# A change to a kernel

A Trainium2 kernel in raw Bass. Each change is traced through the code before it is run; then its result is given, and at the end why.

## The inputs

From the reference program:

~~~python
D_MODEL = 1024
BATCH = 1
SEQ = 256
DEPTH = 1
MEM_LEN = 256
HEAD_DIM = 64
MIX_WIDTH = D_MODEL
DA_WIDTH = MIX_WIDTH // 2
SB_WIDTH = MIX_WIDTH - DA_WIDTH
DA_HEADS = DA_WIDTH // (2 * HEAD_DIM)
DA_V = 2 * HEAD_DIM
SB_HEADS = SB_WIDTH // HEAD_DIM
DA_Q_COLS = DA_HEADS * 2 * HEAD_DIM
DA_K_COLS = DA_HEADS * 2 * HEAD_DIM
DA_V_COLS = DA_HEADS * DA_V
SB_COLS = SB_HEADS * HEAD_DIM
IN_COLS = DA_Q_COLS + DA_K_COLS + DA_V_COLS + 3 * SB_COLS
ROT_DIM = HEAD_DIM // 4
ROPE_THETA = 500000.0
X_HEADS = 4
X_HEAD_DIM = D_MODEL // X_HEADS
D_FF = 4 * D_MODEL
Q_BLOCK = 128
EPS = 1e-6
ROPE_THETA_2 = 10000.0
NORM_EPS = 1e-6
NEG = -1e30
NSA_HEADS = 12
NSA_KV_GROUPS = 3
NSA_HPG = NSA_HEADS // NSA_KV_GROUPS
CMP_BLOCK = 32
CMP_STRIDE = 16
CMP_HIDDEN = 256
SLC_BLOCK = 64
SLC_TOPK = 16
WIN_SIZE = 512
SLC_Q_BLOCK = 64
WIN_Q_BLOCK = 128
DIL_PAIRS = ((128, 1), (512, 4), (2048, 16))
DIL_GROUPS = len(DIL_PAIRS)
DIL_HPG = 4
DIL_HEADS = DIL_GROUPS * DIL_HPG
def setup_inputs(seed=0):
    out = dict(first_inputs(seed))
    for name, value in second_inputs(seed + 1).items():
        if name != "x":
            out[name + "_2"] = value
    return out
def setup_inputs(seed=0):
    import zlib
    import numpy as np
    out = dict(_drawn_inputs(seed))
    spreads = {}
    factors = {'lambda_k1': 3.127,
     'lambda_q2': 3.306,
     'g_subln': 4.834,
     'g_cross': 8.0,
     'g_mem': 8.0,
     'g_mlp': 3.211,
     'norm1_g_2': 7.557,
     'q_norm_a_2': 8.0,
     'k_norm_cmp_2': 8.0,
     'k_norm_slc_2': 8.0,
     'k_norm_win_2': 8.0,
     'cmp_k_pos_2': 5.913,
     'q_norm_b_2': 8.0,
     'k_norm_b_2': 8.0,
     'norm2_g_2': 8.825,
     'cmp_v_pos_2': 6.064}
    for name, (base, spread) in spreads.items():
        noise = np.random.default_rng([zlib.crc32(name.encode()), seed]).standard_normal(out[name].shape)
        drawn = base * np.exp(spread * noise) if base else spread * noise
        out[name] = __import__('jax').numpy.asarray(drawn.astype(out[name].dtype))
    for name, factor in factors.items():
        out[name] = (out[name] * factor).astype(out[name].dtype)
    return out
~~~

## The kernel

This version passes the check below. Parts that the changes do not touch are left out, as marked.

~~~python
import math
from contextlib import ExitStack
import numpy as np
import concourse.bass as bass
from concourse import mybir
D = 1024
S = 256
P = 128
NT = S // P
KT = D // P
HD = 64
EPS = 1e-6
# ... lines 13 to 16 left out
QA, KC, VC, KS, VS, KW, VW, GA, QB, KB, VB, GM = (
# ... lines 18 to 20 left out
C_ID, C_TRI, C_ONE = 0, 128, 256
# ... lines 22 to 26 left out
C_CAUS, C_STR, C_DIL = 644, 772, 900
# ... lines 28 to 49 left out
    for g, (win, dil) in enumerate(DIL):
# ... lines 51 to 56 left out
def build(nc, a, out):
    f32, f32r, bf16, i32 = (mybir.dt.float32, mybir.dt.float32r, mybir.dt.bfloat16, mybir.dt.int32)
    ALU, ACT, AX = mybir.AluOpType, mybir.ActivationFunctionType, mybir.AxisListType
    ctx = ExitStack()
    with ctx:
        def sb(name, shape, dt=f32):
            return ctx.enter_context(nc.sbuf_tensor(name, shape, dt))
        def sem(name):
            return ctx.enter_context(nc.semaphore(name))
# ... lines 66 to 70 left out
        xn = sb("xn", [P, NT, D])
# ... lines 72 to 75 left out
        AR = sb("arena", [P, 16712])
        ST = sb("small", [P, 1710])
        posi = sb("posi", [P, NT], i32)
        PS = ctx.enter_context(nc.psum_tensor("ps", [P, 4096], f32))
# ... lines 80 to 84 left out
        def bank(b, n=1):
            return PS[:, 512 * b:512 * (b + n)]
        ident = cst[:, C_ID:C_ID + P]
        tri = cst[:, C_TRI:C_TRI + P]
        negones = cst[:, C_ONE:C_ONE + P]
        identb = mbf[:, 0:P]
        def maskb(col, n):
            return mbf[:, P + col - C_SMALL:P + col - C_SMALL + n]
        u_qa, u_ka, u_va, u_vs = (AR[:, 1024 * i:1024 * i + 1024].rearrange("p (t c) -> p t c", t=NT)
                                  for i in range(4))
        qaT, kaT, qsT, ksT = (AR[:, 4096 + 1024 * i:5120 + 1024 * i] for i in range(4))
        kmT = AR[:, 8192:10240]
        vm = AR[:, 10240:12288].rearrange("p (t c) -> p t c", t=NT)
        memx = vm
        pr1 = [AR[:, 12288 + 512 * i:12800 + 512 * i] for i in range(4)]
        sbz = [AR[:, 0:768], AR[:, 14336:15104]]
        sba = [AR[:, 768:1536], AR[:, 15104:15872]]
# ... lines 102 to 104 left out
        u2 = AR[:, 0:2 * GM].rearrange("p (t c) -> p t c", t=NT)
# ... lines 106 to 115 left out
        pr2 = [AR[:, 14664 + 512 * i:15176 + 512 * i] for i in range(4)]
# ... lines 117 to 129 left out
        den, nmx = small(160), small(160)
        coef = small(4)
# ... lines 132 to 135 left out
        nlam = small(1)
# ... lines 137 to 173 left out
        evac_done = sem("evac_done")
# ... lines 175 to 186 left out
        sc_done = sem("sc_done")
        mx_done = sem("mx_done")
# ... lines 189 to 192 left out
        post_done = sem("post_done")
        sub_sq, sub_y0 = sem("sub_sq"), sem("sub_y0")
        z_done, z_ln = sem("z_done"), sem("z_ln")
        z_sp, z_cum, z_at, z_pv = sem("z_sp"), sem("z_cum"), sem("z_at"), sem("z_pv")
# ... lines 197 to 212 left out
        row_step = sem("row_step")
# ... lines 214 to 216 left out
        strips, halves = [], []
# ... lines 218 to 222 left out
        def row_strip(parts, x, k0, first=False, last=False, mode="acc"):
# ... lines 224 to 251 left out
        IN2 = len(strips)
# ... lines 253 to 270 left out
        W1_PARTS = [(kT.rearrange("p (k n) -> p k n", n=256), "cmp_k_w1_2", 8, 6),
# ... lines 272 to 275 left out
                    (xn[:, 1, 512:1024].rearrange("p (k n) -> p k n", n=256), "cmp_v_w1_2", 14, 2)]
        half_of = {}
        for n, (_, _, s) in enumerate(halves):
            if s is not None:
                half_of.setdefault(s, []).append(n)
        W1_AT = (half_of[IN2 + 2][1], half_of[IN2 + 3][0], half_of[IN2 + 3][1])
# ... lines 282 to 288 stand in the diff
                continue
            else:
                banks = [0, 1, 2, 3]
            d["need_evac"] = max(pair_user[b] for b in banks)
            if d["mode"] in ("tok", "T") or d["last"]:
                evacs += 1
                d["evac"] = evacs
# ... lines 296 to 303 left out
            return base + (0 if j == 0 else 2 * j - 1)
        def down_strip(base, j):
            return base + (15 if j == 7 else 2 * j + 2)
        units = []
# ... lines 308 to 321 stand in the diff
                segs = []
                for hh in (2 * pair, 2 * pair + 1):
# ... lines 324 to 337 stand in the diff
                    g = hh // 4
# ... lines 339 to 371 stand in the diff
        def gain_src(g):
            v = a[NORMS[g]]
            v = v if len(v.shape) == 1 else v[0]
# ... lines 375 to 379 left out
        def _(sp):
            sp.dma_start(h[:, :, :], a["x"].rearrange("o (t p) d -> p (o t) d", p=P)).then_inc(x_loaded, 16)
            sp.dma_start(gbuf[0][:, :], gain_src(0)).then_inc(gain_loaded[0], 16)
            sp.dma_start(cst[:, :], a["cst"][:, 0:C_SMALL]).then_inc(cst_loaded, 16)
# ... lines 384 to 396 left out
            for n, (src, size, s) in enumerate(halves):
                if n in W1_AT:
                    sp.wait_ge(norm_used, 4)
                    sp.wait_ge(tb_done, 32)
                    for dst, kv, k0, nk in W1_PARTS[2 * W1_AT.index(n):2 * W1_AT.index(n) + 2]:
                        src1 = a[kv][0].rearrange("(k p) n -> p k n", p=P)[:, k0:k0 + nk, :]
                        sp.dma_start(dst, src1).then_inc(w1_loaded, 16)
                if n in gains_at:
                    g = gains_at[n]
                    sp.wait_ge(norm_used, g - 1)
                    if g == 6:
                        sp.wait_ge(gates_in, 2)
                    sp.dma_start(gbuf[g % 2][:, :], gain_src(g)).then_inc(gain_loaded[g], 16)
                if n >= 3:
                    if n - 3 < 2:
                        sp.wait_ge(lo_first, n - 2)
                    if n - 3 == 0:
                        sp.wait_ge(lo_done, 1)
                    elif n - 3 == 1:
                        pass
                    elif n - 3 == RAW_W1:
                        sp.wait_ge(raw_used, 1)
                    else:
                        sp.wait_ge(lo_done, los(n - 3))
                dst = RAW[n % 3][:, 0:size].rearrange("p (k n) -> p k n", k=src.shape[1])
                sp.dma_start(dst, src).then_inc(raw_loaded[n % 3], 16)
                if n == 3:
                    sp.dma_start(memx, a["mem"].rearrange("o (t p) d -> p (o t) d", p=P)).then_inc(mem_loaded, 16)
                    sp.dma_start(gbuf[1][:, :], gain_src(1)).then_inc(gain_loaded[1], 16)
                if n == 4:
                    sp.dma_start(AR[:, 0:C_ALL - C_SMALL], a["cst"][:, C_SMALL:C_ALL]).then_inc(msk_loaded, 16)
                with nc.allow_non_contiguous_dma(reason="one position per partition"):
                    for small_dst, small_src in misc[6 * (n - 5):6 * (n - 4)] if 5 <= n <= 7 else []:
                        sp.dma_start(small_dst, small_src).then_inc(misc_loaded, 16)
            for b in range(4):
                t, c = b // 2, slice(512 * (b % 2), 512 * (b % 2) + 512)
                sp.wait_ge(res_done, b + 1)
                sp.dma_start(out[0, P * t:P * t + P, c], h[:, t, c]).then_inc(out_stored, 16)
            sp.wait_ge(out_stored, 64)
        @block.gpsimd
        def _(pool):
            for s in range(NS):
                if s == IN2 + 13:
                    pool.wait_ge(dl_weights, 1)
                    for t in range(NT):
# ... lines 442 to 446 left out
                        G.tensor_tensor(u2[:, t, 512:768], u2[:, t, 512:768], u2[:, t, 768:1024],
                                        ALU.add).then_inc(pool_step, 1)
                        pool.wait_ge(pool_step, 2 * t + 2)
                        G.tensor_tensor(xn[:, t, 768:1024], u2[:, t, 512:768], u2[:, t, 1024:1280],
                                        ALU.add).then_inc(dl_mixed, 1)
# ... lines 452 to 463 left out
        def _(act):
            chain = [0]
            def link(ins):
                chain[0] += 1
                ins.then_inc(act_step, 1)
                act.wait_ge(act_step, chain[0])
            def norm_stats(i, src):
# ... lines 471 to 473 left out
                for t in range(NT):
                    link(nc.scalar.activation(xn[:, t, :] if i == 1 else junk, src[:, t, :], ACT.Square,
                                              accum_out=ss_n[:, 2 * i + t:2 * i + t + 1]))
                c = slice(2 * i, 2 * i + 2)
                link(nc.scalar.activation(nr_n[:, c], ss_n[:, c], ACT.Ln, scale=1.0 / D, bias=eps))
                nc.scalar.activation(y0_n[:, c], nr_n[:, c], ACT.Exp, scale=-0.5).then_inc(norm_sq, 1)
# ... lines 480 to 505 left out
            def exps(n):
                u = units[n]
                dn, nm = den_of(n)
                act.wait_ge(mx_done, n + 1)
# ... lines 510 to 519 stand in the diff
            nc.scalar.activation(lame[:, 0:1], eps, ACT.Copy)
            fill_hi()
            hi(0)
            hi(1)
# ... lines 524 to 534 left out
            nc.scalar.activation(lame, lams, ACT.Exp).then_inc(lam_exp, 1)
# ... lines 536 to 545 left out
            for half in range(2):
                if half == 0:
                    hi(9, 0)
                js = (2 * half, 2 * half + 1)
                for j in js:
# ... lines 551 to 557 stand in the diff
                    nc.scalar.activation(sbz[j % 2], sbz[j % 2], ACT.Ln, bias=1.0).then_inc(z_ln, 1)
                if half == 0:
                    act.wait_ge(sub_sq, 1)
                    link(nc.scalar.activation(y0_s, ss_s, ACT.Ln, scale=1.0 / P, bias=eps))
                    nc.scalar.activation(y0_s, y0_s, ACT.Exp, scale=-0.5).then_inc(sub_y0, 1)
                    hi(9, 1)
                for j in (2 * half, 2 * half + 1):
# ... lines 565 to 571 stand in the diff
            fill_hi()
            hi(13)
            act.wait_ge(src_ready, 1)
            norm_stats(2, h)
            hi(14)
            hi(15)
            for n in range(U_X, U_A):
# ... lines 579 to 603 left out
            def head_stats(i, col, heads):
# ... lines 605 to 607 left out
                nc.scalar.activation(v, u2[:, :, col:col + 64 * heads], ACT.Square).then_inc(hn_sq, 1)
# ... lines 609 to 611 left out
                nc.scalar.activation(y0_h[:, 0:m], y0_h[:, 0:m], ACT.Exp, scale=-0.5).then_inc(hn_y0, 1)
            hi(IN2 + 3)
            act.wait_ge(evac_done, strips[IN2 + 1]["evac"])
# ... lines 615 to 617 left out
            act.wait_ge(evac_done, strips[IN2 + 3]["evac"])
# ... lines 619 to 622 left out
            nc.scalar.activation(sgn, sgn, ACT.Exp, scale=-1.0).then_inc(sg_exp, 1)
            act.wait_ge(ge_arg, 1)
            nc.scalar.activation(hu, hu, ACT.Exp).then_inc(ge_exp, 1)
# ... lines 626 to 628 left out
            nc.scalar.activation(y0_h[0:15, 0:3], y0_h[0:15, 0:3], ACT.Exp, scale=-0.5).then_inc(kc_y0, 1)
            act.wait_ge(evac_done, strips[IN2 + 5]["evac"])
            head_stats(3, QB, 12)
            hi(IN2 + 8)
            act.wait_ge(evac_done, strips[IN2 + 6]["evac"])
# ... lines 634 to 636 left out
            nc.scalar.activation(scb[:, :], scb[:, :], ACT.Exp).then_inc(cs_exp, 1)
# ... lines 638 to 667 left out
        def _(dve):
# ... lines 669 to 672 left out
            def link(ins):
                chain[0] += 1
                ins.then_inc(dve_step, 1)
                dve.wait_ge(dve_step, chain[0])
# ... lines 677 to 724 left out
            def evac(s, dst, scale=None, rows=None, rb=False):
# ... lines 726 to 765 left out
            def broadcast_rstd(i, dst):
# ... lines 767 to 772 left out
                V.tensor_scalar(rB, dst[:, 0:S], -1.0, None, ALU.mult).then_inc(rb_taken, 1)
# ... lines 774 to 778 left out
            for b in range(4):
                t, c = b // 2, slice(512 * (b % 2), 512 * (b % 2) + 512)
                V.tensor_tensor(xn[:, t, c], h[:, t, c], gbuf[0][:, c], ALU.mult).then_inc(xn_ready, 1)
# ... lines 782 to 789 left out
            V.tensor_copy(identb, ident).then_inc(masks_ready, 1)
# ... lines 791 to 812 left out
            V.tensor_reduce(lams, lamp.rearrange("p (a c) -> p a c", a=2), AX.X, ALU.add).then_inc(lam_arg, 1)
            def rope1(u):
# ... lines 815 to 817 left out
                sc = scs.rearrange("p (s t f) -> p s t f", s=2, t=NT)
# ... lines 819 to 825 left out
                V.tensor_tensor(x2, tmp[2], tmp[3], ALU.add).then_inc(qk_ready, 1)
# ... lines 827 to 838 left out
            evac(4, ksT, 1.0, rb=True)
            evac(5, u_vs, rows=rstd_n[:, 0:2])
            def unit_loop(n0, n1, post, hook):
                for i in range(n0, n1 + 2):
# ... lines 843 to 850 stand in the diff
                            dve.wait_ge(pv_done, i - 2)
                        V.tensor_copy(units[i - 1]["pr"][2 + (i - 1) % 2], bank(6)).then_inc(pt_done, 1)
                    if i - 2 >= n0:
                        dve.wait_ge(pv_done, i - 1)
                        post(i - 2, units[i - 2])
                    hook(i)
# ... lines 857 to 875 stand in the diff
            dve.wait_ge(tb_done, 8)
            link(V.tensor_scalar(gsub, gsub, 1.0 - LAM_INIT, None, ALU.mult))
            dve.wait_ge(lam_exp, 1)
            link(V.tensor_tensor(nlam, lame[:, 1:2], lame[:, 0:1], ALU.subtract))
            link(V.tensor_scalar(nlam, nlam, -LAM_INIT, None, ALU.add))
            unit_loop(0, U_X, post_diff, hook_diff)
            def sub_norm():
                ya = xn[:, :, 0:512]
                link(V.tensor_tensor(sq1.rearrange("p (t c) -> p t c", t=NT), ya, ya, ALU.mult))
                V.tensor_reduce(ss_s, sq1.rearrange("p (s c) -> p s c", c=P), AX.X, ALU.add).then_inc(sub_sq, 1)
# ... lines 886 to 888 left out
                rv = rs_s.rearrange("p (t h) -> p t h", t=NT)
                link(V.tensor_tensor(yv, yv, bc(rv.unsqueeze(3), [P, NT, 4, P]), ALU.mult))
                link(V.tensor_tensor(yv, yv, bc(gsub.unsqueeze(1).unsqueeze(1), [P, NT, 4, P]), ALU.mult))
# ... lines 892 to 898 stand in the diff
                evac(8 + half, vm[:, :, 512 * half:512 * half + 512])
            dve.wait_ge(z_pv, 4)
            for t in range(NT):
                V.tensor_copy(xn[:, t, 512:1024], bank(2 + t)).then_inc(xn_ready, 2)
# ... lines 903 to 906 left out
            row_scale(2)
            broadcast_rstd(2, bank(7))
            evac(12, qxT[:, 0:1024], 0.0625, rb=True)
# ... lines 910 to 916 stand in the diff
                dve.wait_ge(post_done, n + 1)
                signal(xn_ready, 1)
            unit_loop(U_X, U_A, post_cross, lambda i: None)
# ... lines 920 to 925 left out
            def activate(j, done, a0, abuf, i=None):
# ... lines 927 to 929 left out
                V.scalar_tensor_tensor(act_q.rearrange("p (c u) -> p c u", u=S),
                                       bank(4 + 2 * (j % 2), 2).rearrange("p (c u) -> p c u", u=S), 0.0,
                                       bc(rB.unsqueeze(1), [P, 4, S]), ALU.max, ALU.mult).then_inc(up_evac, 1)
# ... lines 933 to 963 left out
            def head_norm(i, col, heads, gain, outs):
# ... lines 965 to 979 left out
                V.tensor_reduce(ss_h[:, 0:2 * heads], sqb[:, 0:n].rearrange("p (s c) -> p s c", c=HD),
                                AX.X, ALU.add).then_inc(hn_ss, 1)
# ... lines 982 to 1052 left out
            V.tensor_reduce(ss_h[0:15, 0:3], kt_.rearrange("p (g c) -> p g c", g=3), AX.X, ALU.add).then_inc(kc_ss, 1)
# ... lines 1054 to 1089 left out
            V.tensor_tensor(s3, s3, bc(smax.unsqueeze(2), [P, 24, CMP_N]), ALU.subtract).then_inc(cs_arg, 1)
# ... lines 1091 to 1094 left out
            g4 = sgn.rearrange("p (t m b) -> p t m b", t=NT, b=3)
# ... lines 1096 to 1098 left out
            V.tensor_tensor(pc.rearrange("p (s c) -> p s c", c=32)[:, :, 0:15], s3,
                            bc(cden.unsqueeze(2), [P, 24, CMP_N]), ALU.mult).then_inc(pc_ready, 1)
# ... lines 1101 to 1104 left out
            for b in range(3):
# ... lines 1106 to 1108 left out
                else:
                    dve.wait_ge(tb_done, tb[0] + 1)
                    src = bank(4 + tb[0] % 4)
                    link(V.tensor_copy(xn[:, t, c:768], src[:, 0:768 - c]))
                    V.tensor_copy(xn[:, t + 1, 0:c + 512 - 768], src[:, 768 - c:512]).then_inc(tb_evac, 1)
                    tb[0] += 1
                    dve.wait_ge(tb_evac, tb[0])
            for b in range(3):
                tb_take(lambda src: V.tensor_scalar(qbT[:, 512 * b:512 * b + 512], src, 0.125, None, ALU.mult))
            for b in range(3):
# ... lines 1119 to 1142 stand in the diff
                dve.wait_ge(strip_done, s + 1)
                src = bank(strips[s]["pair"], 2).rearrange("p (t c) -> p t c", t=NT)
                V.tensor_tensor(u2[:, :, gate_cols[g]:gate_cols[g] + 512], src,
                                bc(r45.unsqueeze(2), [P, NT, 512]), ALU.mult).then_inc(evac_done, 1)
                dve.wait_ge(evac_done, strips[s]["evac"])
                signal(gates_in, 1)
            lse = dl[1].rearrange("p (t g i) -> p t g i", t=NT, g=3)
            d8v = [x.rearrange("p (t i) -> p t i", t=NT) for x in d8]
            def dilation_lse():
                dve.wait_ge(post_done, U_N)
                signal(dl_den, 1)
                link(V.reciprocal(dl[2], dil_den))
            def dilation_max():
                dve.wait_ge(dl_ln, 1)
                link(V.tensor_tensor(dl[1], dl[0], dil_nm, ALU.subtract))
                link(V.tensor_reduce(d8v[0], lse.rearrange("p t g i -> p t i g"), AX.X, ALU.max))
                V.tensor_tensor(lse, lse, bc(d8v[0].unsqueeze(2), [P, NT, 3, 4]), ALU.subtract).then_inc(dl_arg, 1)
            def dilation_weights():
                dve.wait_ge(dl_exp, 1)
                link(V.tensor_reduce(d8v[1], lse.rearrange("p t g i -> p t i g"), AX.X, ALU.add))
                link(V.reciprocal(d8[2], d8[1]))
# ... lines 1164 to 1171 stand in the diff
                    dilation_max()
                if i == U_N + 6:
                    dilation_weights()
                    signal(dl_weights, 1)
# ... lines 1176 to 1184 left out
            for b in range(4):
# ... lines 1186 to 1191 left out
                V.tensor_tensor(xn[:, t, c], xn[:, t, c], gb, ALU.add).then_inc(xn_ready, 1)
# ... lines 1193 to 1201 left out
        def _(pe):
            T = nc.tensor
# ... lines 1204 to 1207 left out
            row_n = [0]
            bcasts = [0]
            def switch_rows(last):
                row_n[0] += 1
                last.then_inc(row_step, 1)
                pe.wait_ge(row_step, row_n[0])
# ... lines 1214 to 1224 left out
            def strip(s, first=0, last=None, fill_waits={}, i=None):
# ... lines 1226 to 1244 left out
                b0 = 4 + 2 * (d["j"] % 2) if m == "up" else d.get("pair", 0)
# ... lines 1246 to 1285 left out
            def fill(k, posts={}):
                for b in range(4):
                    if b in posts:
                        pe.wait_ge(post_done, posts[b])
# ... lines 1290 to 1297 left out
            def broadcast_rstd(dst):
                bcasts[0] += 1
                pe.wait_ge(diag_ready, 2 * bcasts[0])
                T.matmul(dst[:, 0:S], negones, diag, start=True, stop=True).then_inc(rb_done, 1)
            def head_T(src, n_pairs):
                for b in range(n_pairs // 2):
                    dst = tb_bank()
                    for q in range(4):
                        pair, t = 2 * b + q // 2, q % 2
                        last = T.transpose(dst[:, P * q:P * q + P], src(pair, t), ident)
                    last.then_inc(tb_done, 1)
            def unit_loop(n0, n1, hook):
                for i in range(n0, n1 + 2):
                    if i < n1:
# ... lines 1312 to 1335 stand in the diff
                            pe.wait_ge(pt_done, i - 1)
                        for q in range(4):
                            last = T.transpose(bank(6)[:, P * q:P * q + P],
                                               units[i - 1]["pr"][(i - 1) % 2][:, P * q:P * q + P], ident)
                        last.then_inc(tr_done, 1)
                    if i - 2 >= n0:
# ... lines 1342 to 1344 left out
                        if n >= 1:
                            pe.wait_ge(post_done, n)
# ... lines 1347 to 1354 left out
            def row_strips(s):
                strip(s, fill_waits={0: tb[0] - 3, 8: tb[0] - 1})
# ... lines 1357 to 1372 left out
            strip(0, fill_waits={0: tb[0] - 2, 8: tb[0]})
# ... lines 1374 to 1380 left out
            for u in (u_qa, u_ka):
                head_T(lambda pair, t: u[:, t, P * pair:P * pair + P], 4)
            strip(4)
            strip(5)
            pe.wait_ge(masks_ready, 2)
# ... lines 1386 to 1418 stand in the diff
                pe.wait_ge(z_at, j + 1)
# ... lines 1420 to 1429 stand in the diff
            for half in range(2):
                z_scores(2 * half)
                z_scores(2 * half + 1)
                strip(8 + half, 0, 12)
                z_sums(2 * half)
                z_sums(2 * half + 1)
                strip(8 + half, 12)
                pe.wait_ge(evac_done, strips[7]["evac"])
# ... lines 1438 to 1446 left out
            pe.wait_ge(evac_done, strips[13]["evac"])
# ... lines 1448 to 1455 left out
            strip(IN2, fill_waits={0: tb[0] - 2, 8: tb[0]})
# ... lines 1457 to 1460 left out
            T.transpose(dst[:, 0:32], vecs[0:32, :], ident[0:32, 0:32]).then_inc(tb_done, 1)
# ... lines 1462 to 1527 left out
            for row in range(4):
                if row:
                    switch_rows(last)
                for b, dst in enumerate(dsts):
                    for q in (row, row + 4):
                        t, hh = divmod(8 * b + q, 12)
# ... lines 1534 to 1537 left out
                    if row == 3:
                        last.then_inc(tb_done, 1)
            pe.wait_ge(hn_done, 4)
            head_T(lambda pair, t: u2[:, t, QB + P * pair:QB + P * pair + P], 6)
            strip(IN2 + 10)
            pe.wait_ge(hn_done, 5)
# ... lines 1544 to 1552 stand in the diff
            row_strips(IN2 + 13)
            fill(8)
            row_strips(IN2 + 15)
            fill(9)
# ... lines 1557 to 1575 left out
def kernel(**inputs):
# ... lines 1577 to 1587 left out
    aps["cst"] = nc.dram_tensor("in_cst", arrays["in_cst"].shape, _mybir.dt.float32, kind="ExternalInput").ap()
# ... lines 1589 to 1592 left out
~~~

## The check

Each version is built for the chip and then run in the instruction-level simulator with its race detector on. The run must end, and the outputs must be finite and agree with the reference within bounds. A version can fail by a data race, a semaphore race, a deadlock, NaN or inf, wrong values, a read of memory that it has not written, or a refusal by the build. The simulator fills memory that was never written with NaN and refuses most reads of bytes that still belong to an earlier tile.

## Change 1, to the kernel above

~~~diff
--- before.py
+++ after.py
@@ -282,7 +282,7 @@
         evacs, pair_user, turn = 0, {0: 0, 1: 0, 2: 0, 3: 0}, 0
         for s, d in enumerate(strips):
             if d["mode"] in ("tok", "T"):
-                d["pair"] = 2 * (turn % 2) if not 6 <= s <= 9 else 2 * (s == 7)
+                d["pair"] = 0 if 6 <= s <= 9 or IN2 + 11 <= s < IN2 + 13 else 2 * (turn % 2)
                 turn += 1
                 banks = [d["pair"], d["pair"] + 1]
             elif d["mode"] == "up":
@@ -308,14 +308,13 @@
         for t, hs in [(0, (0, 1)), (0, (2, 3)), (1, (0,)), (1, (1,)), (1, (2,)), (1, (3,))]:
             w = P * (t + 1)
             segs = []
-            for hh in hs:
-                for c in range(2):
+            for c in range(2):
+                for hh in hs:
                     r = slice(64 * c, 64 * c + 64)
                     segs.append(dict(
                         row=64 * c, qk=[(qaT[r, 256 * hh + P * t:256 * hh + P * t + P], kaT[r, 256 * hh:256 * hh + w])],
-                        mask=[(w - P, maskb(C_CAUS, P))],
                         v=[u_va[:, k, P * hh:P * hh + P] for k in range(t + 1)], vw=P))
-            units.append(dict(kind="diff", t=t, hs=hs, w=w, segs=segs, pr=pr1))
+            units.append(dict(kind="diff", t=t, hs=hs, w=w, segs=segs, pr=pr1, mask=(w - P, maskb(C_CAUS, P))))
         U_X = len(units)
         for t in range(NT):
             for pair in range(2):
@@ -324,14 +323,14 @@
                     segs.append(dict(
                         row=0, qk=[(qxT[:, 256 * k + P * t:256 * k + P * t + P], kmT[:, 256 * k:256 * k + 256])
                             for k in (2 * hh, 2 * hh + 1)],
-                        mask=[], v=[vm[:, k, 256 * hh:256 * hh + 256] for k in range(NT)], vw=256))
-                units.append(dict(kind="cross", t=t, hs=(2 * pair, 2 * pair + 1), w=256, segs=segs, pr=pr1))
+                        v=[vm[:, k, 256 * hh:256 * hh + 256] for k in range(NT)], vw=256))
+                units.append(dict(kind="cross", t=t, hs=(2 * pair, 2 * pair + 1), w=256, segs=segs, pr=pr1, mask=None))
         U_A = len(units)
         for t in range(NT):
             w = P * (t + 1)
             n = 4 if t == 0 else 2
             for u in range(12 // n):
-                hs = tuple(range(n * u, n * u + n))
+                hs = tuple(range(n * u, n * u + n, 2)) + tuple(range(n * u + 1, n * u + n, 2))
                 segs = []
                 for hh in hs:
                     r = slice(64 * (hh % 2), 64 * (hh % 2) + 64)
@@ -339,33 +338,41 @@
                     segs.append(dict(
                         row=r.start, qk=[(qbT[r, 256 * (hh // 2) + P * t:256 * (hh // 2) + P * t + P],
                              kbT[r, 256 * (hh // 2):256 * (hh // 2) + w])],
-                        mask=[(0, maskb(C_DIL + 384 * g + P * t, w))],
                         v=[u2[:, k, VB + 64 * hh:VB + 64 * hh + 64] for k in range(t + 1)], vw=64))
-                units.append(dict(kind="dil", t=t, hs=hs, w=w, segs=segs, pr=pr2))
+                units.append(dict(kind="dil", t=t, hs=hs, w=w, segs=segs, pr=pr2,
+                                  mask=(0, maskb(C_DIL + 384 * (hs[0] // 4) + P * t, w))))
         U_N = len(units)
         for t in range(NT):
             w = P * (t + 1)
-            for u in range(6 if t == 0 else 12):
-                hs = (2 * u, 2 * u + 1) if t == 0 else (u,)
+            for u, branches in [(u, (0, 1)) for u in range(6)] if t == 0 else [(u, (b,)) for u in range(6) for b in range(2)]:
+                hs = (2 * u, 2 * u + 1)
                 segs = []
                 for hh in hs:
                     r = slice(64 * (hh % 2), 64 * (hh % 2) + 64)
                     g = hh // 4
-                    for b, vcol in ((0, VS), (1, VW)):
-                        kc = 768 * b + 256 * g
+                    for b in branches:
+                        vcol, kc = (VS, VW)[b], 768 * b + 256 * g
                         segs.append(dict(
                             row=r.start, qk=[(qT[r, 256 * (hh // 2) + P * t:256 * (hh // 2) + P * t + P], kT[r, kc:kc + w])],
-                            mask=[(w - P, maskb(C_CAUS, P))],
                             v=[u2[:, k, vcol + 64 * g:vcol + 64 * g + 64] for k in range(t + 1)], vw=64))
-                units.append(dict(kind="nsa", t=t, hs=hs, w=w, segs=segs, pr=pr2))
+                units.append(dict(kind="nsa", t=t, hs=hs, w=w, segs=segs, pr=pr2, branches=branches,
+                                  mask=(w - P, maskb(C_CAUS, P))))
         NU = len(units)
         dil_den, dil_nm = small(24), small(24)
         def den_of(n):
             u = units[n]
             if u["kind"] == "dil":
-                b = 12 * u["t"] + u["hs"][0]
-                return dil_den[:, b:b + len(u["segs"])], dil_nm[:, b:b + len(u["segs"])]
-            return den[:, 4 * n:4 * n + len(u["segs"])], nmx[:, 4 * n:4 * n + len(u["segs"])]
+                b, k = 12 * u["t"] + u["hs"][0], len(u["segs"])
+                return [x[:, b:b + k].rearrange("p (s r) -> p r s", r=2) for x in (dil_den, dil_nm)]
+            k = len(u["segs"])
+            return [x[:, 4 * n:4 * n + k].rearrange("p (r s) -> p r s", r=2) for x in (den, nmx)]
+        def z_bank(j):
+            return bank(4 + 2 * (j % 2), 2).rearrange("p (h x) -> p h x", h=2)[:, :, 0:384]
+        def wide(x):
+            return x.rearrange("p (h x) -> p h x", h=2)
+        def scores_of(n):
+            half = bank(4 - 2 * (n % 2), 2).rearrange("p (r x) -> p r x", r=2)[:, :, 0:256]
+            return half.rearrange("p r (s w) -> p r s w", w=units[n]["w"])
         NORMS = ["g_mix", "g_mem", "g_cross", "g_mlp", "g_final", "norm1_g_2", "norm2_g_2"]
         FILLS = [(0, 0), (1, 0), (0, 6), (1, 10), (0, 12), (1, 14), (1, MLP1 + 14),
                  (0, MLP1 + 16), (1, IN2 + 13), (0, IN2 + 15)]
@@ -510,10 +517,12 @@
                 if n >= 2:
                     act.wait_ge(tr_done, n - 1)
                 last = len(u["segs"]) - 1
+                sc, per = scores_of(n), (last + 1) // 2
                 for i in range(last + 1):
                     c = slice(u["w"] * i, u["w"] * i + u["w"])
-                    x = nc.scalar.activation(u["pr"][n % 2][:, c], bank(4 + n % 2)[:, c], ACT.Exp,
-                                             bias=nm[:, i:i + 1], accum_out=dn[:, i:i + 1])
+                    x = nc.scalar.activation(u["pr"][n % 2][:, c], sc[:, i // per, i % per, :], ACT.Exp,
+                                             bias=nm[:, i // per, i % per:i % per + 1],
+                                             accum_out=dn[:, i // per, i % per:i % per + 1])
                     if i == last:
                         x.then_inc(ex_done, 1)
             act.wait_ge(rope_arg, 1)
@@ -551,7 +560,7 @@
                     act.wait_ge(z_done, j + 1)
                     if j >= 2:
                         act.wait_ge(z_cum, j - 1)
-                    link(nc.scalar.activation(sbz[j % 2], bank(4 + 2 * (j % 2), 2)[:, 0:768], ACT.Abs))
+                    link(nc.scalar.activation(wide(sbz[j % 2]), z_bank(j), ACT.Abs))
                 for j in js:
                     link(nc.scalar.activation(sbz[j % 2], sbz[j % 2], ACT.Exp, scale=-1.0))
                 for j in js:
@@ -565,7 +574,7 @@
                     act.wait_ge(z_cum, j + 1)
                     if j >= 2:
                         act.wait_ge(z_pv, j - 1)
-                    nc.scalar.activation(sba[j % 2], bank(4 + 2 * (j % 2), 2)[:, 0:768], ACT.Exp).then_inc(z_at, 1)
+                    nc.scalar.activation(wide(sba[j % 2]), z_bank(j), ACT.Exp).then_inc(z_at, 1)
                 hi(10 + half)
             fill_hi()
             hi(12)
@@ -843,8 +852,7 @@
                     if i < n1:
                         u = units[i]
                         dve.wait_ge(sc_done, i + 1)
-                        src = bank(4 + i % 2).rearrange("p (s w) -> p s w", w=u["w"])
-                        V.tensor_reduce(den_of(i)[1], src, AX.X, ALU.max, negate=True).then_inc(mx_done, 1)
+                        V.tensor_reduce(den_of(i)[1], scores_of(i), AX.X, ALU.max, negate=True).then_inc(mx_done, 1)
                     if n0 <= i - 1 < n1:
                         dve.wait_ge(tr_done, i)
                         if i - 1 >= 2:
@@ -857,19 +865,18 @@
             def post_diff(n, u):
                 k = len(u["segs"])
                 nh = k // 2
-                link(V.reciprocal(coef[:, 0:k], den_of(n)[0]))
-                cv = coef[:, 0:k].rearrange("p (h c) -> p h c", c=2)
-                link(V.tensor_scalar(cv[:, :, 1], cv[:, :, 1], nlam, None, ALU.mult))
+                link(V.reciprocal(coef[:, 0:k].rearrange("p (r s) -> p r s", r=2), den_of(n)[0]))
+                link(V.tensor_scalar(coef[:, nh:k], coef[:, nh:k], nlam, None, ALU.mult))
                 o = bank(7)[:, 0:P * k].rearrange("p (s c) -> p s c", c=P)
                 w = comb1[:, 0:P * k]
                 V.tensor_tensor(w.rearrange("p (s c) -> p s c", c=P), o,
                                 bc(coef[:, 0:k].unsqueeze(2), [P, k, P]), ALU.mult).then_inc(post_done, 1)
                 dve.wait_ge(post_done, n + 1)
-                wv = w.rearrange("p (h c d) -> p h c d", c=2, d=P)
+                wv = w.rearrange("p (c h d) -> p h c d", c=2, d=P)
                 y = xn[:, u["t"], P * u["hs"][0]:P * u["hs"][0] + P * nh].rearrange("p (h d) -> p h d", d=P)
                 link(V.tensor_tensor(y, wv[:, :, 0, :], wv[:, :, 1, :], ALU.add))
             def hook_diff(i):
-                if i == 4:
+                if i == 3:
                     evac(6, kmT[:, 0:1024])
                 if i == 7:
                     evac(7, kmT[:, 1024:2048])
@@ -892,7 +899,7 @@
             for half in range(2):
                 for j in (2 * half, 2 * half + 1):
                     dve.wait_ge(z_ln, j + 1)
-                    V.scalar_tensor_tensor(sbz[j % 2], bank(4 + 2 * (j % 2), 2)[:, 0:768], 0.0, sbz[j % 2],
+                    V.scalar_tensor_tensor(wide(sbz[j % 2]), z_bank(j), 0.0, wide(sbz[j % 2]),
                                            ALU.max, ALU.add).then_inc(z_sp, 1)
                 if half == 0:
                     sub_norm()
@@ -910,7 +917,7 @@
             evac(13, qxT[:, 1024:2048], 0.0625, rb=True)
             def post_cross(n, u):
                 k = 2
-                link(V.reciprocal(coef[:, 0:k], den_of(n)[0]))
+                link(V.reciprocal(coef[:, 0:k].rearrange("p (r s) -> p r s", r=2), den_of(n)[0]))
                 o = bank(7).rearrange("p (s c) -> p s c", c=256)
                 y = xn[:, u["t"], 256 * u["hs"][0]:256 * u["hs"][0] + 512].rearrange("p (s c) -> p s c", c=256)
                 V.tensor_tensor(y, o, bc(coef[:, 0:k].unsqueeze(2), [P, k, 256]), ALU.mult).then_inc(post_done, 1)
@@ -1119,24 +1126,25 @@
                 tb_take(lambda src: V.tensor_copy(kbT[:, 512 * b:512 * b + 512], src))
             def post_nsa(n, u):
                 k = len(u["segs"])
-                nh = k // 2
-                t, h0 = u["t"], u["hs"][0]
-                link(V.reciprocal(coef[:, 0:k], den_of(n)[0]))
-                cv = coef[:, 0:k].rearrange("p (m b) -> p m b", b=2)
-                link(V.tensor_tensor(cv, cv, g4[:, t, h0:h0 + nh, 1:3], ALU.mult))
+                nb = len(u["branches"])
+                t, h0, b0 = u["t"], u["hs"][0], u["branches"][0]
+                link(V.reciprocal(coef[:, 0:k].rearrange("p (r s) -> p r s", r=2), den_of(n)[0]))
+                cv = coef[:, 0:k].rearrange("p (m b) -> p m b", b=nb)
+                link(V.tensor_tensor(cv, cv, g4[:, t, h0:h0 + 2, 1 + b0:1 + b0 + nb], ALU.mult))
                 w = comb2[:, 0:64 * k]
                 V.tensor_tensor(w.rearrange("p (s c) -> p s c", c=64),
                                 bank(7)[:, 0:64 * k].rearrange("p (s c) -> p s c", c=64),
                                 bc(coef[:, 0:k].unsqueeze(2), [P, k, 64]), ALU.mult).then_inc(post_done, 1)
                 dve.wait_ge(post_done, n + 1)
-                wv = w.rearrange("p (m b c) -> p m b c", b=2, c=64)
-                y = xn[:, t, 64 * h0:64 * h0 + 64 * nh].rearrange("p (m c) -> p m c", c=64)
-                link(V.tensor_tensor(y, y, wv[:, :, 0], ALU.add))
-                link(V.tensor_tensor(y, y, wv[:, :, 1], ALU.add))
+                wv = w.rearrange("p (m b c) -> p m b c", b=nb, c=64)
+                y = xn[:, t, 64 * h0:64 * h0 + 128].rearrange("p (m c) -> p m c", c=64)
+                for b in range(nb):
+                    link(V.tensor_tensor(y, y, wv[:, :, b], ALU.add))
             def post_dil(n, u):
                 k = len(u["segs"])
                 c = 512 + 64 * u["hs"][0]
-                V.tensor_copy(u2[:, u["t"], c:c + 64 * k], bank(7)[:, 0:64 * k]).then_inc(post_done, 1)
+                V.tensor_copy(u2[:, u["t"], c:c + 64 * k].rearrange("p (s r c) -> p r s c", r=2, c=64),
+                              bank(7)[:, 0:64 * k].rearrange("p (r s c) -> p r s c", r=2, c=64)).then_inc(post_done, 1)
             gate_cols = [QB, QB + 512, QB + 1024, QA]
             def gate_evac(g):
                 s = IN2 + 9 + g
@@ -1164,8 +1172,8 @@
                 link(V.tensor_tensor(dl[1], dl[1], dl[2], ALU.mult))
                 link(V.tensor_tensor(lse, lse, bc(d8v[2].unsqueeze(2), [P, NT, 3, 4]), ALU.mult))
             def hook2(i):
-                if i - U_A in (14, 28):
-                    gate_evac(1 + (i - U_A) // 14)
+                if i - U_A in (13, 28):
+                    gate_evac(2 + (i - U_A) // 28)
                 if i == U_N + 2:
                     dilation_lse()
                 if i == U_N + 3:
@@ -1312,24 +1320,22 @@
                         u = units[i]
                         if i >= 2:
                             pe.wait_ge(ex_done, i - 1)
-                        rows, hooked = None, False
-                        for si, sg in sorted(enumerate(u["segs"]), key=lambda e: e[1]["row"]):
-                            if rows is not None and sg["row"] != rows:
-                                row_n[0] += 1
-                                last.then_inc(row_step, 1)
-                                hook(i)
-                                hooked = True
-                                pe.wait_ge(row_step, row_n[0])
-                            rows = sg["row"]
-                            dst = bank(4 + i % 2)[:, u["w"] * si:u["w"] * si + u["w"]]
-                            nq = len(sg["qk"])
-                            for x, (q, k) in enumerate(sg["qk"]):
-                                last = T.matmul(dst, q, k, start=x == 0, stop=x == nq - 1 and not sg["mask"])
-                            for c, m in sg["mask"]:
-                                last = T.matmul(dst[:, c:c + m.shape[1]], identb, m, start=False, stop=True)
+                        sc, per, mask = scores_of(i), len(u["segs"]) // 2, u["mask"]
+                        if mask is not None:
+                            c, m = mask
+                            wide = m.shape[1]
+                            for r in range(2):
+                                T.matmul(sc[:, r, :, c:c + wide], identb, m.unsqueeze(1).broadcast_to([P, per, wide]),
+                                         start=True, stop=False, skip_group_check=True)
+                        for k in range(per):
+                            for r in range(2):
+                                qk = u["segs"][per * r + k]["qk"]
+                                for x, (q, kk) in enumerate(qk):
+                                    first = mask is None and k == 0 and x == 0
+                                    last = T.matmul(sc[:, r, k, :], q, kk, start=first, stop=x == len(qk) - 1,
+                                                    skip_group_check=True)
                         last.then_inc(sc_done, 1)
-                    if i >= n1 or not hooked:
-                        hook(i)
+                    hook(i)
                     if n0 <= i - 1 < n1:
                         pe.wait_ge(ex_done, i)
                         if i - 1 >= 1:
@@ -1386,33 +1392,35 @@
             pe.wait_ge(tb_evac, tb[0])
             pe.wait_ge(evac_done, strips[2]["evac"])
             def hook1(i):
-                strip(6 + i // 4, 8 * (i % 4), 8 * (i % 4) + 8)
+                if i < 3:
+                    strip(6, 11 * i, min(32, 11 * i + 11))
+                elif i > 3:
+                    strip(7, 8 * (i - 4), 8 * (i - 3))
+                if i == 0:
+                    pe.wait_ge(evac_done, strips[5]["evac"])
             unit_loop(0, U_X, hook1)
             def z_scores(j):
                 if j >= 2:
                     pe.wait_ge(z_at, j - 1)
-                b = bank(4 + 2 * (j % 2), 2)
+                b = z_bank(j)
                 for hh in range(2):
-                    if hh:
-                        switch_rows(last)
-                    r = slice(64 * hh, 64 * hh + 64)
-                    for kt in range(2):
-                        w = S - P * kt
-                        c = 512 * kt + w * hh
-                        T.matmul(b[:, c:c + w], ksT[r, S * j + P * kt:S * j + P * kt + P],
-                                 qsT[r, S * j + P * kt:S * j + S], start=hh == 0, stop=True, skip_group_check=True)
-                        last = T.matmul(b[:, c:c + P], identb, maskb(C_STR, P), start=False, stop=True,
-                                        skip_group_check=True)
+                    T.matmul(b[:, hh, :].rearrange("p (s c) -> p s c", c=P)[:, 0:3:2, :], identb,
+                             maskb(C_STR, P).unsqueeze(1).broadcast_to([P, 2, P]), start=True, stop=False,
+                             skip_group_check=True)
+                for kt in range(2):
+                    for hh in range(2):
+                        r = slice(64 * hh, 64 * hh + 64)
+                        last = T.matmul(b[:, hh, 256 * kt:256 * kt + S - P * kt],
+                                        ksT[r, S * j + P * kt:S * j + P * kt + P], qsT[r, S * j + P * kt:S * j + S],
+                                        start=False, stop=True, skip_group_check=True)
                 last.then_inc(z_done, 1)
             def z_sums(j):
                 pe.wait_ge(z_sp, j + 1)
-                b, sp = bank(4 + 2 * (j % 2), 2), sbz[j % 2]
+                b, sp = z_bank(j), sbz[j % 2]
                 for hh in range(2):
-                    T.matmul(b[:, S * hh:S * hh + S], tri, sp[:, S * hh:S * hh + S], start=False, stop=True,
+                    T.matmul(b[:, hh, :], tri, sp[:, 384 * hh:384 * hh + 384], start=False, stop=True,
                              skip_group_check=True)
-                    T.matmul(b[:, S * hh + P:S * hh + S], negones, sp[:, 512 + P * hh:512 + P * hh + P],
-                             start=False, stop=True, skip_group_check=True)
-                    last = T.matmul(b[:, 512 + P * hh:512 + P * hh + P], tri, sp[:, 512 + P * hh:512 + P * hh + P],
+                    last = T.matmul(b[:, hh, P:S], negones, sp[:, 384 * hh + S:384 * hh + 384],
                                     start=False, stop=True, skip_group_check=True)
                 last.then_inc(z_cum, 1)
             def z_out(j):
@@ -1420,10 +1428,11 @@
                 w = sba[j % 2]
                 for hh in range(2):
                     c = 64 * (2 * j + hh)
-                    T.matmul(bank(2)[:, c:c + 64], w[:, S * hh:S * hh + P], u_vs[:, 0, c:c + 64], start=True, stop=True)
-                    T.matmul(bank(3)[:, c:c + 64], w[:, S * hh + P:S * hh + S], u_vs[:, 0, c:c + 64],
+                    a = 384 * hh
+                    T.matmul(bank(2)[:, c:c + 64], w[:, a:a + P], u_vs[:, 0, c:c + 64], start=True, stop=True)
+                    T.matmul(bank(3)[:, c:c + 64], w[:, a + P:a + S], u_vs[:, 0, c:c + 64],
                              start=True, stop=False)
-                    last = T.matmul(bank(3)[:, c:c + 64], w[:, 512 + P * hh:512 + P * hh + P],
+                    last = T.matmul(bank(3)[:, c:c + 64], w[:, a + S:a + 384],
                                     u_vs[:, 1, c:c + 64], start=False, stop=True)
                 last.then_inc(z_pv, 1)
             pe.wait_ge(post_done, U_X)
@@ -1544,9 +1553,13 @@
             head_T(lambda pair, t: u2[:, t, KB + P * pair:KB + P * pair + P], 6)
             pe.wait_ge(tb_evac, tb[0])
             def hook2(i):
-                k = (i - U_A) % 14
-                if i - U_A < 28:
-                    strip(IN2 + 11 + (i - U_A) // 14, 16 * k // 14, 16 * (k + 1) // 14)
+                k = i - U_A
+                if k == 0:
+                    pe.wait_ge(evac_done, strips[IN2 + 10]["evac"])
+                if k < 13:
+                    strip(IN2 + 11, 16 * k // 13, 16 * (k + 1) // 13)
+                elif 14 <= k < 28:
+                    strip(IN2 + 12, 16 * (k - 14) // 14, 16 * (k - 13) // 14)
             unit_loop(U_A, NU, hook2)
             assert tb[0] == TB_Y2, tb[0]
             fill(7, {2: NU})
~~~

### Trace

1. Hunks in order.
- Strip pairs: strips 6-9 and IN2+11, IN2+12 take PSUM banks 0,1.
- Unit tables: one `mask` per unit; segments ordered so that the first half has row 0 and the second row 64; nsa t=1 units become one head pair times one branch.
- `den_of` gives [p, r, s] views; new `z_bank`, `wide`, `scores_of`.
- ACT `exps`, Abs and final Exp use the new views.
- DVE: max reduce, `post_diff`, evac(6) moved to i == 3, z softplus, `post_cross`, `post_nsa`, `post_dil`, gate_evac at 13 and 28.
- PE: scores with the mask first and no `row_step` switch; `hook1`, z_scores, z_sums, z_out, `hook2`.

2. Counts. Diff has 6 units (U_X=6), cross 4 (U_A=10), dil 3+6 (U_N=19), nsa 6+12 (NU=37). `[(u, (b,)) for u in range(6) for b in range(2)]` is 12, as before, so every unit-count semaphore value keeps its meaning. `den` needs 4*37=148 of 160.

3. Shape of `scores_of`. `bank(4 - 2 * (n % 2), 2)` is banks 4,5 for even n and 2,3 for odd n. Each bank contributes columns 0:256, split by w. With w=128 units have 4 segments, per=2; with w=256, 2 segments, per=1. Diff t=0 has 2 branches times 2 heads; t=1 has 2 times 1; cross 2; dil 4 or 2; nsa 4 or 2. Every unit fills exactly 2*per views.

4. Do the removed row switches leave two row tiles in one bank? Segment index per*r+k: diff has c outer, so r=c and row=64c. Dil with n=4 has hs=(0,2,1,3), so rows 0,0,64,64. Nsa has the head outer, even then odd. Thus row 0 always writes the lower bank and row 64 the upper one. Cross uses full rows in both. The PSUM page forbids different row tiles accessing the same bank at the same time, and here they never share one; the mask matmul spans all 128 rows. `sc_done` sits on the last matmul, and the TensorE page says matmuls complete in program order. The missing `row_step` wait therefore exposes nothing.

5. Written bits. The mask matmul has start=True, clearing the whole bank and setting its own columns; it is issued once per bank. For diff t=1, w=256, mask columns are 128:256: qk with start=False overwrites 0:128 (bits clear) and adds in 128:256. For per=2, both masks go out in one matmul through `broadcast_to([P, per, wide])`, 256 columns, before any qk, so no later start wipes them. Cross has mask None: first is true at k==0, x==0, and x=1 adds. Adding 0 or the large negative first gives the same sums.

6. Is one mask per unit right? Dil t=0 unit u holds heads 4u..4u+3, all in group u = hs[0]//4; t=1 pairs (2u,2u+1) share a group. Width w equals the mask width. Causal masks use (w-P). Correct.

7. Denominators. Dil: `"p (s r) -> p r s"` at [r,s] is column 2s+r, and segment r*per+s is head hs[0]+2s+r. They agree, so the flat dil_den stays in head order. Others are flat r*per+s. `nm[:, i // per, i % per:i % per + 1]` is [P,1]. The reduce takes [p,r,s,w] to [p,r,s] with one PSUM input: legal for VectorE.

8. Posts. `post_diff`: segments are (c h), `coef[:, nh:k]` is the c=1 half and gets nlam; `"p (c h d) -> p h c d"` matches. `post_nsa`: coef is (m b); gates `1+b0:1+b0+nb` pick slc or win; t=1 unit (u,0) then (u,1) both add into the same 128 columns of xn, in DVE order with `link`. `post_dil`: source (r s c), target (s r c), head 2s+r again. The PV placement lines are left out; they index by segment as far as the printed posts show.

9. Banks 2,3 at the diff loop. Scores(1) is the first to write them. Strip 5 has turn 5, pair 2. `if i == 0: pe.wait_ge(evac_done, strips[5]["evac"])` comes after scores(0) and before scores(1), and DVE runs evac(5) before its loop. Closed, with no cycle.

10. Strips 6 and 7 both in banks 0,1. Strip 6 runs 0-11, 11-22, 22-32 at i=0..2; strip 7 runs 0-8 to 24-32 at i=4..7. Strip 7 has need_evac for strip 6, and DVE evacuates 6 at i=3. Before that hook DVE needs sc_done 4, tr_done 3, pv_done 2, all issued by PE no later than i=3. So PE at i=4 gets its evac; with the old i == 4, DVE would first have wanted pv_done 3 from after that strip. Strip 6 reaches step 16 at i=1 rather than i=2; the ACT lines that prepare its weights are left out, so their position against exps(2) cannot be checked.

11. Reuse within a loop: scores(i) waits ex_done i-1, so unit i-2 has been read by ACT, which itself waited for the DVE max. On leaving a loop PE has waited `ex_done` for the last unit, so z_out in banks 2,3 and later row strips follow all score reads.

12. Stick-breaking. Per head 384 columns: 0:256 for kt=0, 256:384 for kt=1. The mask goes to blocks 0 and 2 of three, `[:, 0:3:2, :]`, count 2. Qk for kt=0 adds on 0:128 and overwrites 128:256; kt=1 adds on 256:384. Head hh has its own bank. z_sums adds tri over all 384, and negones of `sp[:, 384 * hh + S:384 * hh + 384]` to P:S; z_out takes a:a+P, a+P:a+S, a+S:a+384. `wide(sbz)` packs 2 by 384 densely, so flat Exp and Ln cover the same 768 bytes-for-bytes elements. All agree.

13. Cross loop: PE waits evac of strip 13 before it, printed; z_out waited z_at 4, so banks 4,5 are free of ACT's last z reads.

14. Last loop. Scores(10) use banks 4,5 after tb_evac; the k == 0 wait for strip IN2+10 precedes scores(11) in 2,3. `gate_evac(1)` itself is in left-out lines; hook2 calls only 2 and 3, and evac counts ascend, so it lies before the loop. Strip IN2+11 ends at k=12 (16*13//13=16); DVE takes it at k=13 with 2+13//28=2; strip IN2+12 starts at k=14 and waits that evac. It ends at k=27; gate_evac(3) falls at k=28, i=38=NU+1, the last trip. `fill(7, {2: NU})` follows the loop's own ex_done waits.

15. Names: `wide` in the PE loop is a local integer; the helper of that name is used only by ACT and DVE. `IN2` is bound before the pair loop. The PSUM group check is skipped on every new mixed-region matmul.

16. Weighing: no fault found. The riskiest new access is odd units' scores in banks 2,3 against strip evacuation, closed by the waits on `strips[5]["evac"]` and `strips[IN2 + 10]["evac"]`. Remaining doubt is a hang from the earlier second half of strip 6, which printed lines do not show. The forecast is a pass.

Verdict before the run: it passes the check (chance of passing: 84 in 100).

### Result

The version passed the check. It also gave the right result on a Trainium2 chip.

## Why change 1 passed

A near version failed with a data race:

~~~text
PsumBankConflict: PSUM bank conflict (core 0): DVE READ(ps) and the earlier PE WRITE(ps) both use PSUM bank 4, partitions 0-31, and nothing orders them: the earlier instruction is PE instruction #464 and engine DVE is only synchronized with PE instructions through #439.
Prior Instruction I-3557 :  PE Matmult out=[dt.float32@ps_set+2304:[[4096, 128], [1, 256]]] in=[dt.bfloat16@mbf_set+128:[[1536, 128], [0, 2], [1, 128]], dt.bfloat16@mbf_set:[[1536, 128], [1, 128]]] start_tensor_calc=True stop_tensor_calc=False tile_size=(128, 128) tile_position=(0, 0) 
[cut]
~~~

From that version to this one (the hunks that bear on the fault; 2 others are left out):

~~~diff
--- before.py
+++ after.py
@@ -283,5 +283,5 @@
         for s, d in enumerate(strips):
             if d["mode"] in ("tok", "T"):
-                d["pair"] = 2 * (turn % 2) if not 6 <= s <= 9 else 2 * (s == 7)
+                d["pair"] = 0 if 6 <= s <= 9 or IN2 + 11 <= s < IN2 + 13 else 2 * (turn % 2)
                 turn += 1
                 banks = [d["pair"], d["pair"] + 1]
@@ -372,5 +372,5 @@
             return x.rearrange("p (h x) -> p h x", h=2)
         def scores_of(n):
-            half = PS[:, 2048:3072].rearrange("p (r x) -> p r x", r=2)[:, :, 256 * (n % 2):256 * (n % 2) + 256]
+            half = bank(4 - 2 * (n % 2), 2).rearrange("p (r x) -> p r x", r=2)[:, :, 0:256]
             return half.rearrange("p r (s w) -> p r s w", w=units[n]["w"])
         NORMS = ["g_mix", "g_mem", "g_cross", "g_mlp", "g_final", "norm1_g_2", "norm2_g_2"]
@@ -1393,5 +1393,10 @@
             pe.wait_ge(evac_done, strips[2]["evac"])
             def hook1(i):
-                strip(6 + i // 4, 8 * (i % 4), 8 * (i % 4) + 8)
+                if i < 3:
+                    strip(6, 11 * i, min(32, 11 * i + 11))
+                elif i > 3:
+                    strip(7, 8 * (i - 4), 8 * (i - 3))
+                if i == 0:
+                    pe.wait_ge(evac_done, strips[5]["evac"])
             unit_loop(0, U_X, hook1)
             def z_scores(j):
@@ -1549,7 +1554,11 @@
             pe.wait_ge(tb_evac, tb[0])
             def hook2(i):
-                k = (i - U_A) % 14
-                if i - U_A < 28:
-                    strip(IN2 + 11 + (i - U_A) // 14, 16 * k // 14, 16 * (k + 1) // 14)
+                k = i - U_A
+                if k == 0:
+                    pe.wait_ge(evac_done, strips[IN2 + 10]["evac"])
+                if k < 13:
+                    strip(IN2 + 11, 16 * k // 13, 16 * (k + 1) // 13)
+                elif 14 <= k < 28:
+                    strip(IN2 + 12, 16 * (k - 14) // 14, 16 * (k - 13) // 14)
             unit_loop(U_A, NU, hook2)
             assert tb[0] == TB_Y2, tb[0]
~~~

The easiest place to break is the overlap of consecutive units. PE issues scores(i) once `ex_done` has reached i-1, which covers units up to i-2 only. Scores(i) may therefore be written while DVE takes the max of unit i-1 and ACT exponentiates it.

The line that keeps this right is `half = bank(4 - 2 * (n % 2), 2)`: even units hold banks 4 and 5, odd units banks 2 and 3.

The near version kept both parities in `PS[:, 2048:3072]`, split at column `256 * (n % 2)`. Its message shows a PE write at ps+2304, which is bank 4 column 256, an odd unit. It is a mask matmul (`identb`, two blocks of 128, start set), with DVE reading bank 4 unordered. The read is likely the max of the preceding even unit. Disjoint columns do not help: the PSUM page sets the hazard by bank and quadrant, and the message reports it by bank and partitions.

Taking banks 2 and 3 needed them free. `d["pair"] = 0 if 6 <= s <= 9 or IN2 + 11 <= s < IN2 + 13` keeps the strips that run inside the loops off them. The waits on `strips[5]["evac"]` and `strips[IN2 + 10]["evac"]` at the first trip hold the first odd unit back until earlier strips are evacuated.

The trace in hindsight. The forecast was right. Steps 3, 9, 11 and 14 decided it: parity gives separate bank pairs, reuse is ordered two units back, and strips are evacuated before banks 2 and 3 are taken. The trace never says why units i-1 and i need different banks, which is the near version's fault; step 3 gives the arithmetic only. Step 8's PV placement, step 9's "turn 5, pair 2" (the strip modes are not printed), step 13's z_out order and step 14's place for `gate_evac(1)` rest on left-out lines. The pass in the simulator settles step 10's doubt about a hang from strip 6's weights there; the correct chip run shows none in that run.

To carry over. When score buffers for consecutive pipelined units are repacked in PSUM, check that a unit written while its predecessor is still being read sits in other banks, not just other columns, and that every earlier user of the newly taken banks is waited for.
